# A change to a kernel

A Trainium2 kernel in Tile. Each change is traced through the code before it is run; then its result is given, and at the end why.

## The inputs

From the reference program:

~~~python
D_MODEL = 1024
BATCH = 1
SEQ = 1024
DEPTH = 2
DEC_BATCH = 8
DEC_SEQ = 1
PAST_LEN = 512
PAGE_SIZE = 128
N_MIXERS = 2
N_A_LAYERS = (DEPTH + 1) // 2
N_B_LAYERS = DEPTH // 2
CHUNK = 128
D_SGU = D_MODEL
SGU_GROUPS = 8
SGU_GROUP_DIM = D_SGU // SGU_GROUPS
N_HEADS = 8
HEAD_DIM = D_MODEL // N_HEADS
N_KV_HEADS = 2
KV_GROUP = N_HEADS // N_KV_HEADS
N_IDX_HEADS = 8
IDX_DIM = 64
TOPK_MAX = 256
Q_BLOCK = 128
Q_COLS = N_HEADS * HEAD_DIM
KV_COLS = N_KV_HEADS * HEAD_DIM
QI_COLS = N_IDX_HEADS * IDX_DIM
PROJ_B = Q_COLS + 2 * KV_COLS + QI_COLS + IDX_DIM + N_IDX_HEADS
D_FF = 2816
CONV_W = 3
ALPHA = (2 * DEPTH) ** 0.25
BETA = (8 * DEPTH) ** -0.25
LN_EPS = 1e-5
N_MOD = 6
kernel_name = 'hybrid_sgu_dsa_convglu_step'
~~~

The reference program's inputs, by name, type and shape:

~~~text
x_prompt: float32 [1, 1024, 1024]
x_sample: float32 [8, 1, 1024]
cache_k: float32 [1, 40, 128, 2, 128]
cache_v: float32 [1, 40, 128, 2, 128]
cache_kidx: float32 [1, 40, 128, 64]
state_conv: float32 [2, 8, 2, 2816]
page_table: int32 [8, 4]
c_prompt: float32 [1, 1024]
c_sample: float32 [8, 1024]
w_ada: float32 [2, 1024, 6144]
b_ada: float32 [2, 6144]
ln_g: float32 [2, 2, 1024]
ln_b: float32 [2, 2, 1024]
sgu_w_in: float32 [1, 1024, 2048]
sgu_b_in: float32 [1, 2048]
sgu_norm_g: float32 [1, 1024]
sgu_norm_b: float32 [1, 1024]
sgu_w_s: float32 [1, 8, 128, 128]
sgu_b_s: float32 [1, 8, 128]
sgu_w_out: float32 [1, 1024, 1024]
dsa_w_in: float32 [1, 1024, 2120]
dsa_w_out: float32 [1, 1024, 1024]
ffn_w_up: float32 [2, 1024, 5632]
ffn_conv_w: float32 [2, 3, 2816]
ffn_conv_b: float32 [2, 2816]
ffn_w_down: float32 [2, 2816, 1024]
~~~

## The kernel

This version passes the check below. Parts that the changes do not touch are left out, as marked.

~~~python
from collections import deque
from contextlib import ExitStack
import concourse.bass as bass
import concourse.tile as tile
from concourse import mybir
from concourse._compat import with_exitstack
F32 = mybir.dt.float32
F32R = mybir.dt.float32r
I32 = mybir.dt.int32
BF = mybir.dt.bfloat16
AF = mybir.ActivationFunctionType
OP = mybir.AluOpType
AX = mybir.AxisListType
D = 1024
KT = 8
NPT = 1024
NB = 8
T = NPT + NB
F = 2816
FT = 22
ALPHA = 4.0 ** 0.25
EPS = 1e-5
CH = [(0, 384), (384, 384), (768, 264)]
NEG = -1.0e30
BIG = 3.0e38
SCALE = 128 ** -0.5
KEEP_P = 256
KEEP_S = 128
NS = 513
SLOT = 1032
@with_exitstack
def hybrid_step(
    ctx: ExitStack, tc: tile.TileContext,
    x_prompt, x_sample, cache_k, cache_v, cache_kidx, state_conv, page_table, c_prompt, c_sample,
    w_ada, b_ada, ln_g, ln_b, sgu_w_in, sgu_b_in, sgu_norm_g, sgu_norm_b, sgu_w_s, sgu_b_s, sgu_w_out,
    dsa_w_in, dsa_w_out, ffn_w_up, ffn_conv_w, ffn_conv_b, ffn_w_down,
    y_prompt, y_sample, o_kp, o_vp, o_kip, o_ks, o_vs, o_kis, o_sgu, o_convp, o_convs,
):
    nc = tc.nc
    V, A, G, PE, SP = nc.vector, nc.scalar, nc.gpsimd, nc.tensor, nc.sync
    big = ctx.enter_context(tc.tile_pool(name="big", bufs=1))
    rpool = ctx.enter_context(tc.tile_pool(name="rp", bufs=1))
    tp = ctx.enter_context(tc.tile_pool(name="tp", bufs=1))
    wp = ctx.enter_context(tc.tile_pool(name="wp", bufs=4))
    raws = ctx.enter_context(tc.tile_pool(name="raws", bufs=3))
    sm = ctx.enter_context(tc.tile_pool(name="sm", bufs=1))
    dram = ctx.enter_context(tc.tile_pool(name="dram", bufs=1, space=bass.MemoryType.DRAM))
    psum = ctx.enter_context(tc.tile_pool(name="psum", bufs=4, space=bass.MemoryType.PSUM))
    if MANUAL:
        ctx.enter_context(tc.manual_schedule())
    BUFS = {"T": 13, "P": 2, "E": 2}
    def Tt(name, dt=F32, tag="T", n=SLOT):
        return tp.tile([128, n], dt, name=name, tag=tag, bufs=BUFS[tag])
    def bank(tag="A"):
        return psum.tile([128, 512], F32, name="ps" + tag, tag="ps" + tag)
    def mm(out, l, r, start, stop):
        PE.matmul(out, l, r, start=start, stop=stop)
    def mm3(out, w, x, first, last):
        mm(out, w[0], x[0], first, False)
        mm(out, w[0], x[1], False, False)
        mm(out, w[1], x[0], False, last)
    def mm3m(out, w, x, first, last):
        mm(out, w[0], x[0], first, False)
        mm(out, w[1], x[0], False, False)
        mm(out, w[0], x[1], False, last)
    def f(ap):
        return ap.bitcast(F32)
    def split(hi, lo, src, e_hi, e_lo):
        if e_hi == "A":
            A.activation(hi, src, AF.Copy)
        elif e_hi == "G":
            G.tensor_scalar(hi, src, 1.0, 0.0, op0=OP.mult, op1=OP.add)
        else:
            V.tensor_copy(hi, src)
        (V if e_lo == "V" else G).tensor_tensor(lo, src, f(hi), op=OP.subtract)
    def load_w(src, cols, pool=None, eng="GG"):
        n = KT * cols
        raw = raws.tile([128, SLOT], F32, name="raw", tag="raw")
        SP.dma_start(raw[:, :n].rearrange("p (k c) -> p k c", k=KT), src.rearrange("(k p) c -> p k c", p=128))
        if pool:
            hi, lo = Tt("whi", F32R, pool), Tt("wlo", F32R, pool)
        else:
            hi = wp.tile([128, SLOT], F32R, name="whi", tag="W")
            lo = wp.tile([128, SLOT], F32R, name="wlo", tag="W")
        split(hi[:, :n], lo[:, :n], raw[:, :n], eng[0], eng[1])
        return (hi[:, :n].rearrange("p (k c) -> p k c", k=KT), lo[:, :n].rearrange("p (k c) -> p k c", k=KT))
    def load_rows(src, pool=None, eng="GG"):
        raw = raws.tile([128, SLOT], F32, name="raw", tag="raw")
        SP.dma_start(raw[:, :1024], src)
        if pool:
            hi, lo = Tt("whi", F32R, pool), Tt("wlo", F32R, pool)
        else:
            hi = wp.tile([128, SLOT], F32R, name="whi", tag="W")
            lo = wp.tile([128, SLOT], F32R, name="wlo", tag="W")
        split(hi[:, :1024], lo[:, :1024], raw[:, :1024], eng[0], eng[1])
        return hi, lo
    Hh = big.tile([128, KT, T], F32R, name="Hh")
    Hl = big.tile([128, KT, T], F32R, name="Hl")
    def load_half(src, j, eng):
        raw = raws.tile([128, SLOT], F32, name="raw", tag="raw")
        SP.dma_start(raw[:, :512].rearrange("p (k c) -> p k c", k=4),
                     src[512 * j:512 * j + 512, :].rearrange("(k p) c -> p k c", p=128))
        w = wp.tile([128, SLOT], F32R, name="wh", tag="W")
        split(w[:, 0:512], w[:, 512:1024], raw[:, :512], eng[0], eng[1])
        return [w[:, 512 * i:512 * i + 512].rearrange("p (k c) -> p k c", k=4) for i in range(2)]
    fq = deque()
    def pump(n=1):
        for _ in range(n):
            if fq:
                fq.popleft()()
    def drain():
        while fq:
            fq.popleft()()
    def dense(w, cols, c, tag="A"):
        c0, n = CH[c]
        b = bank(tag)
        for k in range(KT):
            mm3(b[:cols, :n], (w[0][:, k, :cols], w[1][:, k, :cols]), (Hh[:, k, c0:c0 + n], Hl[:, k, c0:c0 + n]),
                k == 0, k == KT - 1)
        return b
    def dense_half(w, j, c, b):
        c0, n = CH[c]
        for k in range(4):
            mm3(b[:, :n], (w[0][:, k, :], w[1][:, k, :]), (Hh[:, 4 * j + k, c0:c0 + n], Hl[:, 4 * j + k, c0:c0 + n]),
                j == 0 and k == 0, j == 1 and k == 3)
    def blocks_of(c):
        return [[0, 1, 2], [3, 4, 5], [6, 7, 8]][c]
    def ntok(j):
        return 128 if j < 8 else 8
    ident = sm.tile([128, 128], F32, name="ident")
    V.memset(ident, 1.0)
    G.affine_select(out=ident, in_=ident, pattern=[[-1, 128]], compare_op=OP.is_equal, fill=0.0, base=0,
                    channel_multiplier=1)
    mhalf = sm.tile([128, 1], F32, name="mhalf")
    V.memset(mhalf, -0.5)
    def tr(out, in_):
        PE.transpose(out, in_, ident[:in_.shape[0], :in_.shape[0]])
# ... lines 138 to 141 left out
    SCT = sm.tile([128, KT, 32], F32, name="SCT", tag="x1")
# ... lines 143 to 147 left out
    MOD = [sm.tile([128, 48, 9], F32, name=f"MOD{l}") for l in range(2)]
# ... lines 149 to 159 left out
    PAR = sm.tile([128, NPAR], F32, name="PAR")
    def load_params():
        PROW = Tt("prow", tag="E")
# ... lines 163 to 176 left out
    def ada_round(L, r, mk):
        st = {}
        def step(k):
            if k == 0:
                st["b"] = bank("B")
            rw = [mk(), mk()]
            for half in range(2):
                SP.dma_start(rw[half][:, :1024],
                             w_ada[L, k * 128:(k + 1) * 128, 2048 * r + 1024 * half:2048 * r + 1024 * half + 1024])
            for g in range(4):
                PE.matmul(st["b"][32 * g:32 * g + 32, :512], SCT[:, k, :], rw[g // 2][:, (g % 2) * 512:(g % 2 + 1) * 512],
                          start=(k == 0), stop=(k == KT - 1), skip_group_check=True)
        def fin():
            S = mk()
            A.activation(S[:, :512], st["b"], AF.Copy)
            b2 = bank("B")
            for j in range(4):
                tr(b2[:, j * 128:(j + 1) * 128], S[:, j * 128:(j + 1) * 128])
            bb = PAR[:, pBADA + L * 48 + 16 * r:pBADA + L * 48 + 16 * r + 16].rearrange("p (g j) -> p g j", j=4)
            mo = MOD[L][:, 16 * r:16 * r + 16, :].rearrange("p (g j) c -> p g j c", j=4)
            src = b2.rearrange("p (j g c) -> p g j c", j=4, g=4)
            for g in range(4):
                V.tensor_tensor(mo[:, g], src[:, g, :, 0:9], bb[:, g].unsqueeze(2).to_broadcast([128, 4, 9]), op=OP.add)
        out = [lambda k=k: step(k) for k in range(KT)]
        out.append(fin)
        return out
    def rawmk():
        return raws.tile([128, SLOT], F32, name="raw", tag="raw")
    XT = {}
    def newR(name, dt=F32):
        return [rpool.tile([128, KT, CH[c][1]], dt, name=f"{name}{c}", tag=f"R{c}") for c in range(3)]
    R = newR("R")
    def fetch_x(c):
        for j in blocks_of(c):
            XT[j] = rawmk() if c == 0 else Tt("xt")
            SP.dma_start(XT[j][:ntok(j), :D],
                         x_prompt[0, j * 128:(j + 1) * 128, :] if j < 8 else x_sample.rearrange("b s d -> (b s) d"))
    def turn_x(c):
        for k in range(KT):
            b = bank("A")
            for i, j in enumerate(blocks_of(c)):
                tr(b[:, i * 128:i * 128 + ntok(j)], XT[j][:ntok(j), k * 128:(k + 1) * 128])
            if k % 2:
                V.tensor_copy(R[c][:, k, :], b[:, :CH[c][1]])
            else:
                A.activation(R[c][:, k, :], b[:, :CH[c][1]], AF.Copy)
    win = sgu_w_in[0]
    zorder = list(range(8, 16)) + list(range(8))
    pieces = {}
    def zload(i):
        if i < 16:
            m = zorder[i]
            pieces[i] = load_w(win[:, m * 128:(m + 1) * 128], 128, eng="AV" if i < 2 else "GG")
        elif i < 24:
            dt = i - 16
            pieces[i] = load_w(sgu_w_out[0][:, dt * 128:(dt + 1) * 128], 128, pool=[None, None, "T", "T", "T", "T", "T", "T"][dt])
    def mod(L, i):
        return MOD[L][:, 8 * i:8 * i + 8, :]
    def gates(L, i, name):
        gp = sm.tile([128, KT], F32, name=name, tag="gp")
        gs = sm.tile([128, KT, NB], F32, name=name + "s", tag="gs")
        V.tensor_scalar(gp, mod(L, i)[:, :, 0], 1.0, None, op0=OP.add)
        V.tensor_scalar(gs, mod(L, i)[:, :, 1:9], 1.0, None, op0=OP.add)
        return gp, gs
    def affine(L, i, lnix):
        Gp = sm.tile([128, KT], F32, name="Gp", tag="Gp")
        Bp = sm.tile([128, KT], F32, name="Bp", tag="Bp")
        Gs = sm.tile([128, KT, NB], F32, name="Gs", tag="Gs")
        Bs = sm.tile([128, KT, NB], F32, name="Bs", tag="Bs")
        ga = sm.tile([128, KT], F32, name="ga", tag="ga")
        ba = sm.tile([128, KT], F32, name="ba", tag="ba")
        V.tensor_scalar(Gp, mod(L, i + 1)[:, :, 0], 1.0, None, op0=OP.add)
        V.tensor_scalar(Gs, mod(L, i + 1)[:, :, 1:9], 1.0, None, op0=OP.add)
        if lnix is None:
            V.tensor_copy(Bp, mod(L, i)[:, :, 0])
            V.tensor_copy(Bs, mod(L, i)[:, :, 1:9])
        else:
            g = PAR[:, pLNG + 8 * lnix:pLNG + 8 * lnix + 8]
            bb = PAR[:, pLNB + 8 * lnix:pLNB + 8 * lnix + 8]
            V.tensor_tensor(Bp, Gp, bb, op=OP.mult)
            V.tensor_tensor(Bp, Bp, mod(L, i)[:, :, 0], op=OP.add)
            V.tensor_tensor(Gp, Gp, g, op=OP.mult)
            V.tensor_tensor(Bs, Gs, bb.unsqueeze(2).to_broadcast([128, KT, NB]), op=OP.mult)
            V.tensor_tensor(Bs, Bs, mod(L, i)[:, :, 1:9], op=OP.add)
            V.tensor_tensor(Gs, Gs, g.unsqueeze(2).to_broadcast([128, KT, NB]), op=OP.mult)
            V.tensor_scalar(ga, g, ALPHA, None, op0=OP.mult)
            V.tensor_scalar(ba, bb, ALPHA, None, op0=OP.mult)
        return Gp, Bp, Gs, Bs, ga, ba
    def apply(c, k, b, af, R, lo="G", big=False):
        Gp, Bp, Gs, Bs, ga, ba = af
        c0, n = CH[c]
        npr = min(n, NPT - c0)
        ht = Tt("ht") if big else sm.tile([128, 384], F32, name="ht", tag="ht", bufs=2)
        A.activation(Hh[:, k, c0:c0 + npr], b[:, :npr], AF.Identity, scale=Gp[:, k:k + 1], bias=Bp[:, k:k + 1])
        V.tensor_scalar(ht[:, :npr], b[:, :npr], Gp[:, k:k + 1], Bp[:, k:k + 1], op0=OP.mult, op1=OP.add)
        if n > npr:
            V.tensor_tensor(ht[:, npr:n], b[:, npr:n], Gs[:, k, :], op=OP.mult)
            V.tensor_tensor(ht[:, npr:n], ht[:, npr:n], Bs[:, k, :], op=OP.add)
            V.tensor_copy(Hh[:, k, c0 + npr:c0 + n], ht[:, npr:n])
        (V if lo == "V" else G).tensor_tensor(Hl[:, k, c0:c0 + n], ht[:, :n], f(Hh[:, k, c0:c0 + n]), op=OP.subtract)
        if R is not None:
            A.activation(R[c][:, k, :], b[:, :n], AF.Identity, scale=ga[:, k:k + 1], bias=ba[:, k:k + 1])
    def rstd_of(b0, b1, n):
        st = sm.tile([128, 2, 6], F32, name="st", tag="st", bufs=2)
        mv = sm.tile([128, 4], F32, name="mv", tag="mv", bufs=2)
        V.bn_stats(st[:n, 0, :], b0[:n, :512])
        V.bn_stats(st[:n, 1, :], b1[:n, :512])
        V.bn_aggr(mv[:n, 0:2], st[:n].rearrange("p a b -> p (a b)"))
        G.tensor_scalar(mv[:n, 1:2], mv[:n, 1:2], 1.0, EPS, op0=OP.mult, op1=OP.add)
        G.tensor_tensor(mv[:n, 2:3], mv[:n, 1:2], mhalf[:n], op=OP.pow)
        G.tensor_scalar(mv[:n, 3:4], mv[:n, 0:1], mv[:n, 2:3], -1.0, op0=OP.mult, op1=OP.mult)
        return mv[:n, 2:3], mv[:n, 3:4]
    def norm_block(src, j, nt, tag="B"):
        n = ntok(j)
        bb = [bank(tag), bank(tag)]
        for k in range(KT):
            tr(bb[k // 4][:n, (k % 4) * 128:(k % 4 + 1) * 128], src(k))
        rs, nm = rstd_of(bb[0], bb[1], n)
        for i in range(2):
            A.activation(nt[:n, i * 512:(i + 1) * 512], bb[i][:n, :512], AF.Identity, scale=rs, bias=nm)
    def rblock(R, j):
        o = j * 128 - CH[j // 3][0]
        return lambda k: R[j // 3][:, k, o:o + ntok(j)]
    def ln_steps(R, c, af, after=None, tag="B", tags="EP"):
        st = {}
        def t1(j):
            st[j] = rawmk() if j % 3 == 2 else Tt("n", tag=tags[j % 3])
            norm_block(rblock(R, j), j, st[j], tag)
        def t2(k):
            b = bank(tag)
            for i, j in enumerate(blocks_of(c)):
                tr(b[:, i * 128:i * 128 + ntok(j)], st[j][:ntok(j), k * 128:(k + 1) * 128])
            apply(c, k, b, af, R)
        out = [lambda j=j: t1(j) for j in blocks_of(c)] + [lambda k=k: t2(k) for k in range(KT)]
        if after:
            out.append(after)
        return out
    fetch_x(0)
    turn_x(0)
    first = ["T"] * 13 + ["P"] * 2 + ["W"]
    steps = ada_round(0, 0, lambda: wp.tile([128, SLOT], F32, name="adaw", tag="W") if first[0] == "W" else Tt("adaw", tag=first.pop(0)))
    for fn in steps[:8]:
        fn()
    zload(0)
    load_params()
    fetch_x(1)
    fetch_x(2)
    first[:] = ["E"]
    steps[8]()
    af = affine(0, 0, None)
    def first_h(c):
        for k in range(KT):
            apply(c, k, R[c][:, k, :], af, None, "GV"[k % 2])
    first_h(0)
    zload(1)
    wsT = Tt("wsT")
    C = Tt("C")
    wst = wsT[:, :1024].rearrange("p (g t) -> p g t", g=8)
    Cv = C[:, :1024].rearrange("p (g t) -> p g t", g=8)
    D8 = sm.tile([8, 8, 8], F32, name="D8", tag="x3")
    def sgu_consts():
        ws = Tt("ws")
        SP.dma_start(ws[:, :1024].rearrange("p (g s) -> p g s", g=8), sgu_w_s[0].rearrange("g t s -> t g s"))
        G.affine_select(out=ws[:, :1024].rearrange("p (g s) -> p g s", g=8), in_=ws[:, :1024].rearrange("p (g s) -> p g s", g=8),
                        pattern=[[0, 8], [-1, 128]], compare_op=OP.is_ge, fill=0.0, base=0, channel_multiplier=1)
        for i in range(2):
            b = bank("B")
            for g in range(4):
                tr(b[:, g * 128:(g + 1) * 128], ws[:, (4 * i + g) * 128:(4 * i + g + 1) * 128])
            A.activation(wsT[:, i * 512:(i + 1) * 512], b, AF.Copy)
        SP.dma_start(C[:, :1024], bass.AP(tensor=sgu_b_s.tensor, offset=sgu_b_s.offset, ap=[[0, 128], [1, 1024]]))
        ones = sm.tile([128, 128], F32, name="ones", tag="ht", bufs=2)
        V.memset(ones, 1.0)
        for i in range(2):
            b = bank("B")
            mm(b[:, :512], ones, wsT[:, i * 512:(i + 1) * 512], True, True)
            for g in range(4):
                V.scalar_tensor_tensor(Cv[:, 4 * i + g, :], b[:, g * 128:(g + 1) * 128], PAR[:, pSNB + 4 * i + g:pSNB + 4 * i + g + 1],
                                       Cv[:, 4 * i + g, :], op0=OP.mult, op1=OP.add)
        w00 = sm.tile([8, 8], F32, name="w00")
        SP.dma_start(w00, bass.AP(tensor=sgu_w_s.tensor, offset=sgu_w_s.offset, ap=[[0, 8], [128 * 128, 8]]),
# ... lines 358 to 360 left out
    PSC = [sm.tile([128, FT, NB], F32, name=f"PSC{l}") for l in range(2)]
    def conv_state(l):
# ... lines 363 to 373 left out
        def cw(j):
            return PAR[:, pCW + (l * 3 + j) * FT:pCW + (l * 3 + j + 1) * FT].unsqueeze(2).to_broadcast([128, FT, NB])
        t2 = s[:, 352:528].rearrange("p (f b) -> p f b", b=NB)
        V.tensor_tensor(PSC[l], sv[:, 0], cw(0), op=OP.mult)
        V.tensor_tensor(t2, sv[:, 1], cw(1), op=OP.mult)
        V.tensor_tensor(PSC[l], PSC[l], t2, op=OP.add)
        V.tensor_tensor(PSC[l], PSC[l], PAR[:, pCB + l * FT:pCB + (l + 1) * FT].unsqueeze(2).to_broadcast([128, FT, NB]),
                        op=OP.add)
        SP.dma_start(o_convs[l, :, 0, :], state_conv[l, :, 1, :])
    VT = [Tt(f"V{m}") if m < 2 else None for m in range(8)]
    def sgu_v(i, c):
        b = dense(pieces[i], 128, c)
        c0, n = CH[c]
        if VT[i] is None:
            VT[i] = Tt(f"V{i}")
        A.activation(VT[i][:, c0:c0 + n], b[:, :n], AF.Gelu_apprx_tanh, bias=PAR[:, pSBI + 8 + i:pSBI + 9 + i])
        G.tensor_scalar(R[c][:, i, :], R[c][:, i, :], ALPHA, 0.0, op0=OP.mult, op1=OP.add)
# ... lines 391 to 398 left out
    sgu_consts()
    conv_state(0)
    conv_state(1)
    fq.extend(ada_round(0, 1, lambda: Tt("adaw", tag="P")))
    for i in range(2, 8):
        for c in range(3):
            sgu_v(i, c)
            if (3 * i + c) % 2:
                pump(1)
        zload(i + 2)
    drain()
    def mix(j, nt):
        n = ntok(j)
        for i in range(2):
            b = bank("B")
            for g in range(4):
                rhs = wst[:, 4 * i + g, :] if j < 8 else D8[:, 4 * i + g, :]
                mm(b[:, g * 128:g * 128 + n], nt[:n, (4 * i + g) * 128:(4 * i + g + 1) * 128], rhs, True, True)
            for g in range(4):
                m = 4 * i + g
                cc = Cv[:, m, :] if j < 8 else Cv[:, m, 0:1].to_broadcast([128, 8])
                V.scalar_tensor_tensor(VT[m][:, j * 128:j * 128 + n], b[:, g * 128:g * 128 + n],
                                       PAR[:, pSNG + m:pSNG + m + 1], cc, op0=OP.mult, op1=OP.add)
    NT = {}
    def vnorm(j):
        NT[j] = Tt("n", tag="E")
        norm_block(lambda k: VT[k][:, j * 128:j * 128 + ntok(j)], j, NT[j])
    def vmix(j):
        if j == 8:
            g0, g1 = rawmk(), rawmk()
            SP.dma_start(g0[:8, :D], bass.AP(tensor=sgu_norm_g.tensor, offset=sgu_norm_g.offset, ap=[[0, 8], [1, 1024]]))
            SP.dma_start(g1[:8, :D], bass.AP(tensor=sgu_norm_b.tensor, offset=sgu_norm_b.offset, ap=[[0, 8], [1, 1024]]))
            G.tensor_tensor(g0[:8, :D], NT[j][:8, :1024], g0[:8, :D], op=OP.mult)
            G.tensor_tensor(g0[:8, :D], g0[:8, :D], g1[:8, :D], op=OP.add)
            SP.dma_start(o_sgu[0, :, 0, :], g0[:8, :D])
        mix(j, NT[j])
    for j in range(9):
        if j < 8:
            fq.append(lambda j=j: vnorm(j) if j == 0 else None)
        fq.append(lambda j=j: (vnorm(j + 1) if j < 8 else None, vmix(j)))
    U = {}
    def product(m, c):
        c0, n = CH[c]
        V.tensor_tensor(VT[m][:, c0:c0 + n], VT[m][:, c0:c0 + n], U[m][:, c0:c0 + n], op=OP.mult)
    for i in range(8, 16):
        m = i - 8
        U[m] = Tt("U", tag="PPTT"[m % 4])
        for c in range(3):
            b = dense(pieces[i], 128, c)
            c0, n = CH[c]
            A.activation(U[m][:, c0:c0 + n], b[:, :n], AF.Gelu_apprx_tanh, bias=PAR[:, pSBI + m:pSBI + 1 + m])
            pump(2 if i < 12 else 1)
            if i > 11:
                product(m, c)
            if i == 15:
                for k in range(8):
                    split(Hh[:, k, c0:c0 + n], Hl[:, k, c0:c0 + n], VT[k][:, c0:c0 + n], "A", "V")
        if i == 11:
            drain()
            for c in range(3):
                for k in range(4):
                    product(k, c)
            fq.extend(ada_round(0, 2, rawmk))
        zload(i + 2)
    drain()
    for i in range(18, 24):
        zload(i)
    gate = gates(0, 2, "g02")
    def accumulate(R, dt, c, b, gate):
        gp, gs = gate
        c0, n = CH[c]
        npr = min(n, NPT - c0)
        V.scalar_tensor_tensor(R[c][:, dt, :npr], b[:, :npr], gp[:, dt:dt + 1], R[c][:, dt, :npr], op0=OP.mult, op1=OP.add)
        if n > npr:
            t8 = sm.tile([128, 8], F32, name="t8", tag="t8", bufs=2)
            V.tensor_tensor(t8, b[:, npr:n], gs[:, dt, :], op=OP.mult)
            V.tensor_tensor(R[c][:, dt, npr:n], R[c][:, dt, npr:n], t8, op=OP.add)
    def out_proj(pcs, R, gate, af, after=None):
        for c in range(3):
            for dt in range(8):
                b = dense(pcs[dt], 128, c)
                accumulate(R, dt, c, b, gate)
                pump(2)
            fq.extend(ln_steps(R, c, af))
    af = affine(0, 3, 0)
    out_proj([pieces[16 + d] for d in range(8)], R, gate, af)
    def conv_glu(l, R, gate, tail_af, last, slow, prefetch=None):
        up = ffn_w_up[l]
        wl = {}
        def wload(i):
            ff, s = divmod(i, 3)
            if ff >= FT:
                return
            if s < 2:
                wl[ff, s] = load_w(up[:, s * F + ff * 128:s * F + (ff + 1) * 128], 128)
            else:
                wl[ff, s] = load_rows(ffn_w_down[l, ff * 128:(ff + 1) * 128, :], pool="T")
        alast = sm.tile([128, 10, FT], F32, name="alast", tag="x2")
        gg = {}
        dq = deque()
        def down(grp, c, dt):
            c0, n = CH[c]
            b = bank("B")
            for i, ff in enumerate(grp):
                w = wl[ff, 2]
                mm3(b[:, :n], [x[:, dt * 128:(dt + 1) * 128] for x in w], [x[:, c0:c0 + n] for x in gg[ff]],
                    i == 0, i == len(grp) - 1)
            accumulate(R, dt, c, b, gate)
        def dpump(n):
            for _ in range(n):
                if dq:
                    dq.popleft()()
        tick = [0]
        def background():
            pump(2)
            tick[0] += 1
            if slow and not fq and tick[0] % 4 == 0:
                slow.popleft()()
        for i in range(3):
            wload(i)
        for ff in range(FT):
            As, Cc = Tt("As", tag="E"), Tt("Cc", tag="P")
            gh, gl = Tt("gh", F32R), Tt("gl", F32R)
            gg[ff] = (gh, gl)
            w0, w1, w2 = (PAR[:, pCW + (l * 3 + j) * FT + ff:pCW + (l * 3 + j) * FT + ff + 1] for j in range(3))
            cb = PAR[:, pCB + l * FT + ff:pCB + l * FT + ff + 1]
            def gate_part(c):
                c0, n = CH[c]
                npr = min(n, NPT - c0)
                b = dense(wl[ff, 0], 128, c)
                A.activation(As[:, c0:c0 + n], b[:, :n], AF.Copy)
                A.activation(Cc[:, c0:c0 + npr], b[:, :npr], AF.Identity, scale=w2, bias=cb)
                if n > npr:
                    V.scalar_tensor_tensor(Cc[:, NPT:T], b[:, npr:n], w2, PSC[l][:, ff, :], op0=OP.mult, op1=OP.add)
                for d, w in ((1, w1), (2, w0)):
                    a0 = max(c0, d)
                    V.scalar_tensor_tensor(Cc[:, a0:c0 + npr], As[:, a0 - d:c0 + npr - d], w, Cc[:, a0:c0 + npr],
                                           op0=OP.mult, op1=OP.add)
                A.activation(Cc[:, c0:c0 + n], Cc[:, c0:c0 + n], AF.Gelu_apprx_tanh)
            def up_part(c):
                c0, n = CH[c]
                b = dense(wl[ff, 1], 128, c)
                V.tensor_tensor(Cc[:, c0:c0 + n], b[:, :n], Cc[:, c0:c0 + n], op=OP.mult)
                split(gh[:, c0:c0 + n], gl[:, c0:c0 + n], Cc[:, c0:c0 + n], "A", "V")
            order = ("a0", "a1", "a2", "u0", "u1", "u2") if ff else ("a0", "a1", "u0", "u1", "a2", "u2")
            for p in order:
                if ff == 0 and p == "a2":
                    drain()
                (gate_part if p[0] == "a" else up_part)(int(p[1]))
                dpump(4)
                background()
                if p == "a2":
                    wload(3 * ff + 3)
            wload(3 * ff + 4)
            wload(3 * ff + 5)
            A.activation(alast[:, :, ff], As[:, 1022:1032], AF.Copy)
            if ff < FT - 3:
                dq.extend(lambda c=c, dt=dt, ff=ff: down([ff], c, dt) for c in range(3) for dt in range(8))
        dpump(100)
        drain()
        while slow:
            slow.popleft()()
        if prefetch:
            prefetch()
        for c in range(3):
            for dt in range(8):
                down([FT - 3, FT - 2, FT - 1], c, dt)
                pump(2)
            if tail_af:
                fq.extend(ln_steps(R, c, tail_af, (lambda c=c: last(c)) if last else None, "A", "EE"))
            else:
                last(c)
        al = alast.rearrange("p t f -> p (t f)")
        b = bank("B")
        tr(b[:110, 0:128], al[:, 0:110])
        tr(b[:110, 128:256], al[:, 110:220])
        ao = Tt("ao")
        V.tensor_copy(ao[:110, :256], b[:110, :256])
        SP.dma_start(o_convp[l, 0].rearrange("j (f p) -> (j f) p", p=128), ao[0:44, 0:128])
        for s in range(NB):
            t = s + 2
            SP.dma_start(o_convs[l, s, 1].rearrange("(f p) -> f p", p=128),
                         ao[(t % 5) * 22:(t % 5) * 22 + 22, (t // 5) * 128:(t // 5 + 1) * 128])
    gate = gates(0, 5, "g05")
    slow = deque(x for r in range(3) for x in ada_round(1, r, rawmk))
    xsp = [dram.tile([128, KT, CH[c][1]], F32, name=f"xsp{c}") for c in range(3)]
    af_box = {}
    spilled = []
    def spill(c):
        SP.dma_start(xsp[c], R[c])
        spilled.append(c)
    class Lazy:
        def __iter__(self):
            if "v" not in af_box:
                af_box["v"] = affine(1, 0, 1)
            return iter(af_box["v"])
    dwin = dsa_w_in[0]
    dcols = [(2048, 72)] + [(1536 + 128 * i, 128) for i in range(4)] + [(1024 + 128 * i, 128) for i in range(4)] \
        + [(128 * i, 128) for i in range(8)]
    pcs = {}
    def dload(i):
        if i < len(dcols):
            o, n = dcols[i]
            pcs[i] = load_w(dwin[:, o:o + n], n, [None, None, "T", "T", "P"][i] if i < 5 else None, eng=QE if i >= 9 else "GG")
    conv_glu(0, R, gate, Lazy(), spill, slow, lambda: (dload(0), dload(1)))
    misc = Tt("misc")
    at = [0]
    def carve(n, p=128):
        v = misc[:p, at[0]:at[0] + n]
        at[0] += n
        return v
    cmin, m01, bits = carve(128), carve(256), carve(31).bitcast(I32)
    onec, rmask, rep, ET, PN = carve(1), carve(8), carve(128, 8), carve(128, 8), carve(128, 8)
    WI, OS8, WM = carve(64), carve(64), carve(8)
    QSI = sm.tile([64, 8, 32], F32, name="QSI", tag="x1")
    WI = WI.rearrange("p (b c) -> p b c", b=8)
    OS8 = OS8.rearrange("p (b c) -> p b c", b=8)
    V.memset(cmin, BIG)
    G.affine_select(out=cmin, in_=cmin, pattern=[[-1, 128]], compare_op=OP.is_ge, fill=-BIG, base=0, channel_multiplier=1)
    V.memset(m01[:, 0:128], 0.0)
    V.tensor_scalar(m01[:, 128:256], cmin, 0.0, NEG, op0=OP.is_lt, op1=OP.mult)
    V.memset(onec, 1.0)
    for i in range(31):
        V.memset(bits[:, i:i + 1], 1 << i)
    V.memset(rmask, 1.0)
    rv = rmask.rearrange("p (j e) -> p j e", e=2)
    G.affine_select(out=rv, in_=rv, pattern=[[-32, 4], [-8, 2]], compare_op=OP.is_ge, fill=0.0, base=0, channel_multiplier=1)
    G.affine_select(out=rv, in_=rv, pattern=[[32, 4], [8, 2]], compare_op=OP.is_ge, fill=0.0, base=7, channel_multiplier=-1)
    V.memset(rep, 0.0)
    rr = rep.rearrange("p (j e h) -> p j e h", e=4, h=8)
    V.memset(rr[:, :, 0:2, :], 1.0)
    for e in range(2):
        G.affine_select(out=rr[:, :, e, :], in_=rr[:, :, e, :], pattern=[[0, 4], [1, 8]], compare_op=OP.is_equal, fill=0.0, base=0,
                        channel_multiplier=-1)
    b = bank("B")
    tr(b[:8, 0:128], rmask)
    V.tensor_copy(ET, b[:8, 0:128])
    junk = Tt("junk", BF, n=2 * SLOT)
    junkV, junkA = junk[:, 0:1024], junk[:, 1024:2048]
    pidx = sm.tile([128, 8], I32, name="pidx")
    iop = sm.tile([128, 1], F32, name="iop")
    for g in range(4):
        SP.dma_start(pidx[32 * g:32 * g + 32, :], bass.AP(tensor=page_table.tensor, offset=page_table.offset + g, ap=[[0, 32], [4, 8]]),
                     allow_slow_non_contiguous=True)
        G.iota(iop[32 * g:32 * g + 32, :], pattern=[[0, 1]], base=0, channel_multiplier=1, allow_small_or_imprecise_dtypes=True)
    V.tensor_scalar(pidx, pidx, 32.0, iop, op0=OP.mult, op1=OP.add)
    ck = cache_k.rearrange("l n (q r) h d -> (l n q) (r h d)", r=4)
    cv = cache_v.rearrange("l n (q r) h d -> (l n q) (r h d)", r=4)
    cki = cache_kidx.rearrange("l n (q r) d -> (l n q) (r d)", r=4)
    def gather(dst, src, s):
        G.indirect_dma_start(out=dst, out_offset=None, in_=src,
                             in_offset=bass.IndirectOffsetOnAxis(ap=pidx[:, s:s + 1], axis=0))
    KW = Tt("KW")
    KIh, KIl = Tt("KIh", F32R), Tt("KIl", F32R)
    def ki_part(c):
        b = dense(pcs[0], 72, c, "B")
        c0, n = CH[c]
        npr = min(n, NPT - c0)
        A.activation(KIh[0:64, c0:c0 + npr], b[0:64, :npr], AF.Copy)
        V.tensor_copy(KIh[64:128, c0:c0 + npr], b[0:64, :npr])
        V.tensor_tensor(KIl[0:64, c0:c0 + npr], b[0:64, :npr], f(KIh[0:64, c0:c0 + npr]), op=OP.subtract)
        G.tensor_scalar(KIl[64:128, c0:c0 + npr], f(KIl[0:64, c0:c0 + npr]), 1.0, 0.0, op0=OP.mult, op1=OP.add)
        A.activation(KW[0:72, c0:c0 + n], b[0:72, :n], AF.Copy)
    kiT = sm.tile([64, 8], F32, name="kiT")
    kis = sm.tile([8, 64], F32, name="kis", tag="x3")
    wisT = sm.tile([8, 8], F32, name="wisT")
# ... lines 665 to 681 left out
    QI = newR("QI", F32R)
# ... lines 683 to 697 left out
    def S(b):
        if b not in Spk:
            Spk[b] = Tt(f"S{b}"), 0
            if b == 2:
                Spk[4] = Spk[2][0], 384
        t, o = Spk[b]
        return t[:, o:o + 128 * (b + 1)]
    def segs(w):
        return [(s, min(512, w - s)) for s in range(0, w, 512)]
    def idx_steps(b):
        def step(h, s, n):
            p = bank("A" if b < 6 else "B")
            q = QI[b // 3][:, h, (b % 3) * 128:(b % 3 + 1) * 128]
            mm(p[:, :n], q, KIh[:, s:s + n], True, False)
            mm(p[:, :n], q, KIl[:, s:s + n], False, True)
            rl = raws.tile([128, SLOT], F32, name="raw", tag="raw")
            A.activation(rl[:, :n], p[:, :n], AF.Relu, scale=0.125)
            if h == 0:
                V.tensor_scalar(S(b)[:, s:s + n], rl[:, :n], WI[:, b, h:h + 1], None, op0=OP.mult)
            else:
                V.scalar_tensor_tensor(S(b)[:, s:s + n], rl[:, :n], WI[:, b, h:h + 1], S(b)[:, s:s + n], op0=OP.mult, op1=OP.add)
        def diag():
            V.tensor_tensor(S(b)[:, b * 128:], S(b)[:, b * 128:], cmin, op=OP.min)
        return [lambda h=h, s=s, n=n: step(h, s, n) for h in range(8) for s, n in segs(128 * (b + 1))] + [diag]
    def search(name, items, eng):
        m = len(items)
        box = sm.tile([128, 9, m], F32, name="box" + name)
        cnt, acc, s, lim, sg = (box[:, i, :] for i in range(5))
        t, cand, bs, ng = (box[:, i, :].bitcast(I32) for i in range(5, 9))
        def bit(i):
            return bits[:, i:i + 1].to_broadcast([128, m])
        if eng == "V":
            def counts(c):
                for i, (_, x, n, W, K) in enumerate(items):
                    V.tensor_scalar(junkV[:n, :W], x, c if c == 0.0 else f(c[:n, i:i + 1]), 0.0, op0=OP.is_ge, op1=OP.add,
                                    accum_out=cnt[:n, i:i + 1])
# ... lines 734 to 753 left out
            def counts(c, scale):
                for i, (_, x, n, W, K) in enumerate(items):
                    A.activation(junkA[:n, :W], x, AF.Sign, bias=c if c == 0.0 else f(c[:n, i:i + 1]),
                                 scale=scale if scale == -1.0 else scale[:n, i:i + 1], accum_out=cnt[:n, i:i + 1])
# ... lines 758 to 801 left out
    def spin(nv, na):
        for e, n, width in (("V", nv, WV), ("A", na, WA)):
            for _ in range(n):
                for g in list(sq[e])[:width]:
                    if next(g, "end") == "end":
                        sq[e].remove(g)
    def ensure(key):
        while key not in done:
            spin(1, 1)
    def sample_scores():
        kc = [Tt("kc"), Tt("kc")]
        st = {}
        def load(h):
            for s in range(4 * h, 4 * h + 4):
                gather(kc[h][:, (s % 4) * 256:(s % 4 + 1) * 256], cki, s)
# ... lines 817 to 831 left out
        def end():
            SS = Spk[3][0][:, 512:1026]
# ... lines 834 to 852 left out
    t88 = sm.tile([8, 8], F32, name="t88")
    ready = set()
    def starts(key):
        ready.add(key)
        for name, eng, keys in PLAN:
            if key in keys and ready.issuperset(keys):
                items = [(k, S(k), 128, 128 * (k + 1), KEEP_P) if k != "s" else (k, Spk[3][0][:8, 512:512 + NS], 8, NS, KEEP_S)
                         for k in keys]
                sq[eng].append(search(name, items, eng))
# ... lines 862 to 881 left out
    VO = []
    knT = sm.tile([128, 2, 8], F32, name="knT")
    ksr, vsr = rawmk()[:8, :256], sm.tile([8, 256], F32, name="vsr", tag="x2")
    def kv_rows(kf, keep, srow, o_p, o_s):
        dst = []
        def go(i):
            if i % 2 == 0:
                dst.append(Tt("KO", tag="E") if keep is None else Tt("VO"))
                if keep is not None:
                    keep.append(dst[-1])
            b = bank("B")
            for j in range(2):
                for h in range(2):
                    tr(b[:, j * 256 + h * 128:j * 256 + (h + 1) * 128], kf[h][:, (2 * i + j) * 128:(2 * i + j + 1) * 128])
            A.activation(dst[i // 2][:, (i % 2) * 512:(i % 2 + 1) * 512], b, AF.Copy)
            if i % 2:
                SP.dma_start(o_p[0, 0, (i // 2) * 512:(i // 2 + 1) * 512].rearrange("(a p) h d -> p a (h d)", p=128),
                             dst[i // 2][:, :1024].rearrange("p (a c) -> p a c", a=4))
        def end():
            b = bank("B")
            for h in range(2):
                tr(b[:8, h * 128:(h + 1) * 128], kf[h][:, NPT:T])
            V.tensor_copy(srow, b[:8, :256])
            SP.dma_start(o_s[0, :, 0].rearrange("b h d -> b (h d)"), srow)
# ... lines 906 to 930 left out
    Q = newR("Q")
    def q_part(p, h, c, tag="A"):
        b = dense(pcs[p], 128, c, tag)
        A.activation(Q[c][:, h, :], b[:, :CH[c][1]], AF.Copy)
# ... lines 935 to 944 left out
        def load(n):
            if n < 16:
                i, j = seq[n]
                wt[n] = load_half(src[:, i * 128:(i + 1) * 128], j, QE)
        def unit(n):
            i, j = seq[n]
            for c in chunks:
                if j == 0:
                    bk[c] = bank("B")
                dense_half(wt[n], j, c, bk[c])
                if j == 1:
                    out(i, c, bk[c])
            load(n + depth)
# ... lines 958 to 962 left out
    def mask(b):
        return m01[:, 128:256] if b == 0 else (m01 if b == 1 else S(b))
    def qk_head(b, h):
        W = 128 * (b + 1)
# ... lines 967 to 973 left out
        if W <= 384 and h % 4 < 2:
            L = sm.tile([128, 384], F32, name="L", tag="ht", bufs=2)
        else:
            L = wp.tile([128, SLOT], F32, name="L", tag="W")
        Lt[b, h] = L
        mx = sm.tile([128, 4], F32, name="mx", tag="mx", bufs=8)
# ... lines 980 to 1010 left out
    def sample_attention():
        QSA = Tt("QSA")
# ... lines 1013 to 1019 left out
        L = QSA[:, 512:1025]
        KT2 = [Tt("kt")[:, :1024], Tt("kt")[:, :1024]]
        ms = sm.tile([128, 4], F32, name="ms")
        t8 = sm.tile([128, 8], F32, name="t8b")
        def keys(s):
            kc = Tt("kc", tag="E")
            gather(kc[:, :1024], ck, s)
            kt = st["kt", s] = KT2[s // 2 % 2]
            for v in range(2):
                b = bank("B")
                for r in range(4):
                    tr(b[:, r * 128:(r + 1) * 128], kc[:, r * 256 + v * 128:r * 256 + (v + 1) * 128])
                A.activation(kt[:, v * 512:(v + 1) * 512].rearrange("d (p r) -> d r p", r=4),
                             b.rearrange("d (r p) -> d r p", r=4), AF.Copy)
        def scores(ss):
            if "p" not in st:
                st["p"] = bank("A")
            for v in range(2):
                for s in ss:
                    r0, first = 32 * (s // 2), s % 2 == 0 and v == 0
                    PE.matmul(st["p"][r0:r0 + 32, :512], qsa[:, s, v, :], st["kt", s][:, v * 512:(v + 1) * 512], start=first, stop=False,
                              skip_group_check=True)
        def softmax():
            ensure("s")
            SS = Spk[3][0][:, 512:1026]
# ... lines 1045 to 1050 left out
            for j in range(4):
                PE.matmul(p[32 * j:32 * j + 32, :512], ET[:, 32 * j:32 * j + 32], SS[:8, :512], start=False, stop=True,
                          skip_group_check=True)
            pm = bank("B")
# ... lines 1055 to 1064 left out
        def transposed():
            b = bank("B")
            for r in range(4):
                tr(b[:, r * 128:(r + 1) * 128], L[:, r:512:4])
            st["PT"] = KT2[0]
            A.activation(st["PT"][:, :512], b, AF.Copy)
            V.tensor_scalar(t8, rmask, L[:, 512:513], None, op0=OP.mult)
            b = bank("B")
            tr(b[:8, :128], t8)
            V.tensor_copy(PN, b[:8, :128])
        def values(ss):
            if "o" not in st:
                st["o"] = bank("A")
            kc = {}
            for s in ss:
                kc[s] = Tt("kc", tag="E")
                gather(kc[s][:, :1024], cv, s)
            def od(s):
                r0 = 32 * (s % 4)
                return st["o"][r0:r0 + 32, (s // 4) * 256:(s // 4 + 1) * 256]
            for r in range(4):
                for s in ss:
                    PE.matmul(od(s), st["PT"][:, r * 128 + 32 * (s // 2):r * 128 + 32 * (s // 2) + 32], kc[s][:, r * 256:(r + 1) * 256],
                              start=(r == 0), stop=False, skip_group_check=True)
            for s in ss:
                PE.matmul(od(s), PN[:, 32 * (s // 2):32 * (s // 2) + 32], vsr, start=False, stop=True, skip_group_check=True)
        def end():
            OS = KT2[1]
            V.tensor_copy(OS[:, :512], st["o"])
            b = bank("B")
            for i in range(4):
                tr(b[:, i * 128:(i + 1) * 128], OS[:, i * 128:(i + 1) * 128])
            for i in range(4):
                bh, v = divmod(i, 2)
                for e in range(2):
                    src = b[:, i * 128:(i + 1) * 128].rearrange("p (j r) -> p j r", j=4)[:, e::2, 8 * e + 4 * v:8 * e + 4 * v + 4]
                    V.tensor_copy(OS8[:, 4 * v:4 * v + 4, 4 * bh + e:4 * bh + e + 3:2], src.rearrange("p j g -> p g j"))
            split(Hh[:, :, NPT:T], Hl[:, :, NPT:T], OS8, "A", "V")
        out = []
        for x in ((0, 2), (1, 3), (4, 6), (5, 7)):
            out += [lambda s=x[0]: keys(s), lambda s=x[1]: keys(s), lambda x=x: scores(x)]
        out += [softmax, transposed]
        out += [lambda x=x: values(x) for x in ((0, 1), (2, 3), (4, 5), (6, 7))]
        return out + [end]
    R1 = {}
    def reload(c):
        R1[c] = rpool.tile([128, KT, CH[c][1]], F32, name=f"R1{c}", tag=f"R{c}")
        SP.dma_start(R1[c], xsp[c])
    gate12 = gates(1, 2, "g12")
    af13 = affine(1, 3, 2)
    def start_out(c):
        start_units(dwo, (c,), lambda dt, c, b: accumulate(R1, dt, c, b, gate12), 1)
        units.append(lambda: fq.extend(ln_steps(R1, c, af13, tags="EE")))
    heads = [(b, h) for b in range(8) for h in range(8)]
    late = deque()
    for i, (b, h) in enumerate(heads):
        if h == 0 and b >= 2:
            ensure(b)
        if (b, h) == (3, 0):
            reload(0)
        if (b, h) == (6, 0):
            reload(1)
        if (b, h) == SAT:
            fq.extend(sample_attention())
        qk_head(b, h)
        late.append((b, h))
        spin(*SPIN[3])
        s, e = ((0, 24), (27, 48), (51, 64))[i // 24]
        if i >= s:
            for _ in range((i + 1 - s) * 17 // (e - s) - (i - s) * 17 // (e - s)):
                if units:
                    units.popleft()()
        if i >= 48:
            pump(2)
        while len(late) > LAG[b]:
            pv_head(*late.popleft())
        if i in (23, 47):
            while units:
                units.popleft()()
            start_out(i // 24)
    while late:
        pv_head(*late.popleft())
    reload(2)
    while units:
        units.popleft()()
        pump(2)
    wo = [load_w(dwo[:, i * 128:(i + 1) * 128], 128, "T" if i > 1 else None, "GV") for i in range(8)]
    drain()
    for i in range(8):
        accumulate(R1, i, 2, dense(wo[i], 128, 2), gate12)
    R = [R1[c] for c in range(3)]
    fq.extend(ln_steps(R, 2, af13))
    gate = gates(1, 5, "g15")
    gbt = {}
    def final(c):
        if c == 0:
            for i, src in enumerate((ln_g, ln_b)):
                gbt[i] = raws.tile([128, SLOT], F32, name="raw", tag="raw")
                SP.dma_start(gbt[i][:, :D], bass.AP(tensor=src.tensor, offset=src.offset + 3 * D, ap=[[0, 128], [1, D]]))
        def go(j):
            n = ntok(j)
            y = Tt("y")
            norm_block(rblock(R, j), j, y, "A")
            V.tensor_tensor(y[:n, :D], y[:n, :D], gbt[0][:n, :D], op=OP.mult)
            V.tensor_tensor(y[:n, :D], y[:n, :D], gbt[1][:n, :D], op=OP.add)
            if j < 8:
                SP.dma_start(y_prompt[0, j * 128:(j + 1) * 128, :], y[:, :D])
            else:
                SP.dma_start(y_sample[:, 0, :], y[:8, :D])
        for j in blocks_of(c):
            fq.append(lambda j=j: go(j))
    conv_glu(1, R, gate, None, final, None)
    drain()
MANUAL = False
PUMP = (3, 4, 4)
WV, WA = 2, 2
LAG = (3, 3, 3, 2, 2, 2, 2, 2)
SPIN = [(1, 1), (3, 3), (2, 2), (1, 1)]
SAT = (6, 0)
ORDER = [0, 1, 2, 3, 5, 7, 4, 6]
QP1 = [0, 1, 2, 3, 4, 5, 6, 7]
QP2 = [7, 6, 5, 4, 3, 2, 1, 0]
QE = "GV"
PLAN = [("V1", "V", (2, 4)), ("A1", "A", (3, 5)), ("V2", "V", (7,)), ("A2", "A", (6, "s"))]
_INS = ['x_prompt', 'x_sample', 'cache_k', 'cache_v', 'cache_kidx', 'state_conv', 'page_table', 'c_prompt', 'c_sample',
        'w_ada', 'b_ada', 'ln_g', 'ln_b', 'sgu_w_in', 'sgu_b_in', 'sgu_norm_g', 'sgu_norm_b', 'sgu_w_s', 'sgu_b_s', 'sgu_w_out',
        'dsa_w_in', 'dsa_w_out', 'ffn_w_up', 'ffn_conv_w', 'ffn_conv_b', 'ffn_w_down']
_OUTS = [(1, 1024, 1024), (8, 1, 1024), (1, 1, 1024, 2, 128), (1, 1, 1024, 2, 128), (1, 1, 1024, 64), (1, 8, 1, 2, 128),
         (1, 8, 1, 2, 128), (1, 8, 1, 64), (1, 8, 1, 1024), (2, 1, 2, 2816), (2, 8, 2, 2816)]
def kernel(**inputs):
    import numpy as _np
    import concourse.bacc as _bacc
    import concourse.tile as _tile
    from concourse.bass_utils import run_bass_kernel_spmd as _run
    nc = _bacc.Bacc("TRN2", target_bir_lowering=False, num_devices=1)
    arrays, args = {}, []
    for name in _INS:
        a = _np.ascontiguousarray(inputs[name])
        arrays[f"in_{name}_dram"] = a
        args.append(nc.dram_tensor(f"in_{name}_dram", a.shape, mybir.dt.from_np(a.dtype), kind="ExternalInput").ap())
    for i, shape in enumerate(_OUTS):
        args.append(nc.dram_tensor(f"out_{i}_dram", shape, F32, kind="ExternalOutput").ap())
    with _tile.TileContext(nc, schedule_with_timeline_sim=True) as tc:
        hybrid_step(tc, *args)
    r = _run(nc, [arrays], core_ids=[0])
    return tuple(r.results[0][f"out_{i}_dram"] for i in range(len(_OUTS)))
~~~

## The check

Each version is built for the chip and then run in the instruction-level simulator with its race detector on. The run must end, and the outputs must be finite and agree with the reference within bounds. A version can fail by a data race, a semaphore race, a deadlock, NaN or inf, wrong values, a read of memory that it has not written, or a refusal by the build. The simulator fills memory that was never written with NaN and refuses most reads of bytes that still belong to an earlier tile. Tile gives a tile its slot at its first write; tiles of one tag take their slots in the order in which the code first writes them, while other ready work may be reordered; a deadlock over slots is found when the kernel is built.

## Change 1, to the kernel above

~~~diff
--- before.py
+++ after.py
@@ -262,11 +262,11 @@
             V.tensor_scalar(ga, g, ALPHA, None, op0=OP.mult)
             V.tensor_scalar(ba, bb, ALPHA, None, op0=OP.mult)
         return Gp, Bp, Gs, Bs, ga, ba
-    def apply(c, k, b, af, R, lo="G", big=False):
+    def apply(c, k, b, af, R, lo="G"):
         Gp, Bp, Gs, Bs, ga, ba = af
         c0, n = CH[c]
         npr = min(n, NPT - c0)
-        ht = Tt("ht") if big else sm.tile([128, 384], F32, name="ht", tag="ht", bufs=2)
+        ht = sm.tile([128, 384], F32, name="ht", tag="ht", bufs=2)
         A.activation(Hh[:, k, c0:c0 + npr], b[:, :npr], AF.Identity, scale=Gp[:, k:k + 1], bias=Bp[:, k:k + 1])
         V.tensor_scalar(ht[:, :npr], b[:, :npr], Gp[:, k:k + 1], Bp[:, k:k + 1], op0=OP.mult, op1=OP.add)
         if n > npr:
@@ -492,7 +492,7 @@
             if s < 2:
                 wl[ff, s] = load_w(up[:, s * F + ff * 128:s * F + (ff + 1) * 128], 128)
             else:
-                wl[ff, s] = load_rows(ffn_w_down[l, ff * 128:(ff + 1) * 128, :], pool="T")
+                wl[ff, s] = load_rows(ffn_w_down[l, ff * 128:(ff + 1) * 128, :], pool="T" if ff < FT - 1 else None)
         alast = sm.tile([128, 10, FT], F32, name="alast", tag="x2")
         gg = {}
         dq = deque()
@@ -518,7 +518,7 @@
             wload(i)
         for ff in range(FT):
             As, Cc = Tt("As", tag="E"), Tt("Cc", tag="P")
-            gh, gl = Tt("gh", F32R), Tt("gl", F32R)
+            gh, gl = Tt("gh", F32R), Tt("gl", F32R, "T" if ff < FT - 1 else "P")
             gg[ff] = (gh, gl)
             w0, w1, w2 = (PAR[:, pCW + (l * 3 + j) * FT + ff:pCW + (l * 3 + j) * FT + ff + 1] for j in range(3))
             cb = PAR[:, pCB + l * FT + ff:pCB + l * FT + ff + 1]
@@ -552,7 +552,7 @@
             wload(3 * ff + 4)
             wload(3 * ff + 5)
             A.activation(alast[:, :, ff], As[:, 1022:1032], AF.Copy)
-            if ff < FT - 3:
+            if ff < FT - 4:
                 dq.extend(lambda c=c, dt=dt, ff=ff: down([ff], c, dt) for c in range(3) for dt in range(8))
         dpump(100)
         drain()
@@ -562,7 +562,7 @@
             prefetch()
         for c in range(3):
             for dt in range(8):
-                down([FT - 3, FT - 2, FT - 1], c, dt)
+                down([FT - 4, FT - 3, FT - 2, FT - 1], c, dt)
                 pump(2)
             if tail_af:
                 fq.extend(ln_steps(R, c, tail_af, (lambda c=c: last(c)) if last else None, "A", "EE"))
@@ -1164,9 +1164,11 @@
         def go(j):
             n = ntok(j)
             y = Tt("y")
-            norm_block(rblock(R, j), j, y, "A")
-            V.tensor_tensor(y[:n, :D], y[:n, :D], gbt[0][:n, :D], op=OP.mult)
-            V.tensor_tensor(y[:n, :D], y[:n, :D], gbt[1][:n, :D], op=OP.add)
+            norm_block(rblock(R, j), j, y, "B" if j in TB else "A")
+            for e, o in ((V, 0), (G, HY)):
+                w = HY if o == 0 else D - HY
+                e.tensor_tensor(y[:n, o:o + w], y[:n, o:o + w], gbt[0][:n, o:o + w], op=OP.mult)
+                e.tensor_tensor(y[:n, o:o + w], y[:n, o:o + w], gbt[1][:n, o:o + w], op=OP.add)
             if j < 8:
                 SP.dma_start(y_prompt[0, j * 128:(j + 1) * 128, :], y[:, :D])
             else:
@@ -1185,6 +1187,8 @@
 QP1 = [0, 1, 2, 3, 4, 5, 6, 7]
 QP2 = [7, 6, 5, 4, 3, 2, 1, 0]
 QE = "GV"
+HY = 640
+TB = (1, 4, 7)
 PLAN = [("V1", "V", (2, 4)), ("A1", "A", (3, 5)), ("V2", "V", (7,)), ("A2", "A", (6, "s"))]
 _INS = ['x_prompt', 'x_sample', 'cache_k', 'cache_v', 'cache_kidx', 'state_conv', 'page_table', 'c_prompt', 'c_sample',
         'w_ada', 'b_ada', 'ln_g', 'ln_b', 'sgu_w_in', 'sgu_b_in', 'sgu_norm_g', 'sgu_norm_b', 'sgu_w_s', 'sgu_b_s', 'sgu_w_out',
~~~

### Trace

1. The diff, hunk by hunk.
 - `apply`: drops the `big` parameter; `ht` is always the `sm` tile, tag `ht`, 2 buffers.
 - `wload`: the down weights of ff = 21 go to tag `W` (4 slots) instead of `T` (13).
 - `gl` of ff = 21 goes to tag `P` (2 slots) instead of `T`.
 - `dq.extend` only for ff < 18, was ff < 19.
 - the closing loop calls `down` on the group 18, 19, 20, 21, was 19, 20, 21.
 - `go`: `norm_block` uses tag `psB` for j in (1, 4, 7), else `psA`; the affine on `y` is split, columns 0:640 on VectorE and 640:1024 on GpSimd.
 - two constants, `HY` = 640 and `TB`.

2. `apply`. Printed callers are `apply(c, k, b, af, R)` and `apply(c, k, R[c][:, k, :], af, None, "GV"[k % 2])`. Neither passes `big`, so the default branch was always taken. The removal changes nothing on the printed lines.

3. The split affine. For o = 0, w = 640; for o = 640, w = 1024 - 640 = 384; together they cover 0:1024 exactly. Operands are `y`, `gbt[0]`, `gbt[1]`, all SBUF F32; the Trainium skill's PSUM page bars GpSimd only from PSUM, so these are legal. Each engine's mult reads what ScalarE wrote to `y` (`A.activation(nt[:n, i * 512:(i + 1) * 512], ...)`), and each add follows its own mult on the same columns; Tile tracks those edges. The store reads both column ranges. Closed. `HY` and `TB` are module names, set before `kernel` is called.

4. Does each weight group sum correctly? With ff < 18 queued and 18 to 21 grouped, each ff from 0 to 21 is accumulated exactly once per (c, dt). Start is `i == 0`, stop is `i == len(grp) - 1`, one accumulation group per bank tile. The arithmetic closes.

5. Tag `P` at ff = 21: first writes run Cc20, Cc21, gl21. `gl` is first written in `up_part(0)` by the subtract of `split`, after Cc21. It needs Cc20's slot, whose last reader is ff 20's last `split`. That is earlier work, so it frees. Closed.

6. Tag `W` in layer 0. Order: wl[21,0] (2 slots), wl[21,1] (2), wl[21,2] (2), then the prefetch `dload(0)` (2) and `dload(1)` (2). wl[21,2] takes wl[21,0]'s slots after `gate_part(2)`; dload(0) takes wl[21,1]'s after `up_part(2)`. dload(1) must wait for wl[21,2], read until the last `down`. Does any closing-loop work need dload(1)? `pcs[1]` is consumed after `conv_glu` returns, no further `W` tile is written in the loop, and its raw tile holds 1 of 3 `raw` slots, leaving 2 for the j % 3 == 2 rows of `ln_steps`. Other ready work may pass it, so this wait is late but not circular.

7. Tag `T` at the closing loop. Each of ff 18, 19, 20 holds gh, gl, whi, wlo in `T`: 3 x 4 = 12. ff 21 holds only gh in `T` (gl in `P`, weights in `W`): 1. Total 13, and `BUFS["T"]` is 13. Before, 19 to 21 held 12 and one slot was free. Reaching 13 is feasible: gh21 needs ff 17's slots, and ff 17's 24 `down` calls are all issued by `dpump(4)` over the six parts of ff 18.

8. When are those 13 released? `down` for (c = 2, dt = 7) reads, for every ff in the group, `x[:, dt * 128:...]` of the weights and `x[:, c0:c0 + n]` of `gg[ff]`. So every one of the 13 stays live until the 24th `down`. No `T` slot frees before it.

9. Does anything in the loop write a new `T` tile? In layer 0, `ln_steps(..., "A", "EE")` uses `E` and raw tiles, and `last` is `spill`; `ao` is written after the loop. Nothing needed, so layer 0 closes. In layer 1, `tail_af` is None and `last(c)` is `final`, which queues `go(j)`, and `go` has `y = Tt("y")`, default tag `T`. These are pumped inside the loop.

10. Code order in layer 1, `fq` being empty after `drain()`. c = 0: eight downs, then `final(0)` queues go(0), go(1), go(2). c = 1, dt = 0: down, then `pump(2)` runs go(0) and go(1). dt = 1: down, go(2). dt 2 to 7: downs, then `final(1)` queues go(3), go(4), go(5). c = 2, dt = 0: down, go(3), go(4). dt = 1: down, go(5). dt 2 to 7: downs.
 y0's first write therefore stands before down(1,1), and needs a 14th `T` slot until down(2,7) is done.

11. Could the downs overtake the stalled `y` writes, so that the wait resolves by reordering? A down needs one `psB` bank, VectorE for `accumulate`, tiles already written and, for c = 2, a `t8` slot, which the same `accumulate` frees. If VectorE and ScalarE work passes the stalled `y` work, only `psB` (4 banks) decides. Its first-write order is: down(1,0); go(1) two banks; down(1,1) to down(1,7); down(2,0); go(4) two banks; down(2,1) and on.
 go(1)'s two banks are read by `A.activation(nt...)`, whose output is y1. y1 follows y0 in tag `T`, and y0 has no slot. So go(1) keeps 2 of 4 banks. Downs (1,1) to (2,0) cycle through the other 2. go(4) then takes those 2, and its release needs y4, behind y1. All 4 `psB` banks are held, and down(2,1) cannot be placed.

12. The cycle: down(2,1) waits for a `psB` bank; the banks wait for the y1 and y4 writes; those wait for a `T` slot; the `T` slots wait for down(2,7), which comes after down(2,1) in the same tag. Reordering cannot open it, because both tags take first writes in code order. With y in strict program order the stall arises earlier, at y0.
 Could a free `T` slot come from elsewhere? Step 7 counts exactly 13 live tiles in a 13-slot tag, and older `T` tiles only reduce the room.

13. Weighing. Values, the engine split, and tags `P` and `W` close. One fault remains: `T` is full through the last `down` while `y` is written inside the loop, and go(1) and go(4) on `psB` take all the banks that the remaining downs need. It holds on every schedule allowed by first-write order. Left-out lines (`search`, `pv_head`, `softmax` and others) do not touch this loop. Forecast: a deadlock over slots, found at build.

Verdict before the run: it deadlocks (chance of passing: 4 in 100).

### Result

The version deadlocked.

~~~text
DeadlockException: Deadlock detected!
Tile y_25411 (needed by I-25430, InstActivation from kernel.py::296) is waiting for a slot of tag 'T' of pool 'tp' (bufs=13); all of that tag's slots are held by gh_24365, gh_24707, gh_24905, gh_25103, gl_24366, gl_24708, gl_24906, whi_24358, whi_24700, whi_24898, wlo_24359, wlo_24701, wlo_24899.
Tile mv_25489 (needed by I-25492, InstBNStatsAggregate from kernel.py::284) is waiting for a slot of tag 'mv' (without tag= or offset=, a tile's tag is its name) of pool 'sm' (bufs=2); all of that tag's slots are held by mv_25423, mv_25449.
Tile psA_25605 (needed by I-25607, InstMatmult from kernel.py::137) is waiting for a slot of tag 'psA' (without tag= or offset=, a tile's tag is its name) of pool 'psum' (bufs=4); all of that tag's slots are held by psA_25412, psA_25413, psA_25478, psA_25479.
Tile psB_25656 (needed by I-25657, InstMatmult from kernel.py::57) is waiting for a slot of tag 'psB' (without tag= or offset=, a tile's tag is its name) of pool 'psum' (bufs=4); all of that tag's slots are held by psB_25438, psB_25439, psB_25631, psB_25632.
If the tiles on a line above must be live at the same time, raise bufs= for their tag or give some of them another tag.
  line 1211, in kernel: with _tile.TileContext(nc, schedule_with_timeline_sim=True) as tc:
~~~

## Trying a fix

Steps 7 to 12 found it: the message's 13 holders of `T` are step 7's count, `y_25411` is the waiting y, and `psB_25656` waits on two pairs of banks, as step 11 says. The repair must place `y` outside `T`; `E` is idle in layer 1's closing loop.

~~~diff
--- before.py
+++ after.py
@@ -1164,5 +1164,5 @@
         def go(j):
             n = ntok(j)
-            y = Tt("y")
+            y = Tt("y", tag="E")
             norm_block(rblock(R, j), j, y, "B" if j in TB else "A")
             for e, o in ((V, 0), (G, HY)):
~~~

The `E` slots' last `As` readers precede the closing loop, and `ln_steps` is not called there in layer 1. Each `y` then gets a slot and frees it after its store, without any `down`; its banks and `mv` free in turn. The tile size is the same. `ao` needs `T` only after the last `down`. Two slots for nine `y` tiles add waits on stores, but no circle. A hidden second fault looks unlikely, as layer 0 was already placed. Chance of passing: 93 in 100.

The patched version passed the check.

The pass confirms that the `y` tiles get their slots outside `T`, and that the rest of change 1, tested only together, passes; the patched version was not run on a chip. The patch cures the fault for the check. "without any `down`" is too wide: `norm_block` reads `R`, so `y` needs its own chunk's downs. "must place `y` outside `T`" is too strong: by the same count, one slot of `T` left free, as before change 1, would also let the `y` tiles take turns; that was not run. Given up: after the last down, `y` no longer has the slots of `T`, only two.

## Why change 1 failed

The check's stated rule decides: a tile gets its slot at its first write, and tiles of one tag are first written in code order. A tile written inside the loop therefore cannot wait for a slot that only the loop's last step frees, once later steps need banks that its own work, or work queued behind it in the tag, holds. Before change 1 the group of three left one slot of `T` free, and the `y` tiles took turns in it.

On a chip. The build stops while the instructions are being ordered, so no program exists and nothing reaches a chip.

The trace in hindsight. The forecast was right, and steps 7 to 12 decided it. The message adds two queues that the trace did not count: `mv`, where `mv_25489` waits, and `psA`, where `psA_25605` waits. They are further waits behind the stalled `y` work. The reordering doubt of step 11 is settled: the downs passed the stalled `y` writes as far as down(2,0) and stopped at down(2,1), as that step says. The doubt of step 6 about `dload(1)` is settled by the pass of the patched version, which leaves that wait as it was. The pass also bears out the closed points of step 13, though none was tested alone; its sentence on left-out lines could not be checked from the printed code.

To carry over. When a change lengthens the list of tiles that a loop's last step still reads, add up the live tiles of each tag against its `bufs`, then look for any tile of that tag first written inside the loop, queued closures included. If one exists and the tag is full, check whether the loop's remaining steps need a slot of any tag, such as a PSUM bank, that the stalled work holds, or a value that it has yet to write.
